# A change to a kernel

A Trainium2 kernel in Tile. Each change is traced through the code before it is run; then its result is given, and at the end why.

## The inputs

From the reference program:

~~~python
D_MODEL = 2048
BATCH = 1
SEQ = 256
DEPTH = 1
D_MIX = D_MODEL
A_HEADS = 4
A_HEAD_DIM = 128
A_VDIM = 2 * A_HEAD_DIM
A_WIDTH = A_HEADS * A_VDIM
Q_BLOCK = 128
M_HEADS = 4
M_QK_DIM = 128
M_VDIM = 256
M_WIDTH = M_HEADS * M_VDIM
M_CHUNK = 128
CONV_K = 4
GATE_CAP = 15.0
D_FF = 256 * ((8 * D_MODEL // 3 + 255) // 256)
EPS = 1e-6
SPLIT_SIZES = [
    A_HEADS * 2 * A_HEAD_DIM,
    A_HEADS * 2 * A_HEAD_DIM,
    A_WIDTH,
    M_HEADS * M_QK_DIM,
    M_HEADS * M_QK_DIM,
    M_WIDTH,
    M_WIDTH,
    M_HEADS,
    M_HEADS,
]
N_IN = sum(SPLIT_SIZES)
kernel_name = 'hymba_style_diffattn_mlstm_macaron'
_drawn_inputs = setup_inputs
def setup_inputs(seed: int = 0) -> dict:
    key = jax.random.key(seed)
    ks = jax.random.split(key, 24)
    f32 = jnp.float32
    def nrm(k, shape, scale):
        return jax.random.normal(k, shape, f32) * scale
    def gain(k, shape):
        return 1.0 + 0.02 * jax.random.normal(k, shape, f32)
    f_bias = jnp.linspace(3.0, 6.0, M_HEADS, dtype=f32)[None, :] + nrm(ks[13], (DEPTH, M_HEADS), 0.1)
    return {
        'x': nrm(ks[0], (BATCH, SEQ, D_MODEL), 1.0),
        'ffn1_norm': gain(ks[1], (DEPTH, D_MODEL)),
        'ffn1_w_gate': nrm(ks[2], (DEPTH, D_MODEL, D_FF), D_MODEL ** -0.5),
        'ffn1_w_up': nrm(ks[3], (DEPTH, D_MODEL, D_FF), D_MODEL ** -0.5),
        'ffn1_w_down': nrm(ks[4], (DEPTH, D_FF, D_MODEL), D_FF ** -0.5),
        'mix_norm': gain(ks[5], (DEPTH, D_MODEL)),
        'w_in': nrm(ks[6], (DEPTH, D_MODEL, N_IN), D_MODEL ** -0.5),
        'lam_q1': nrm(ks[7], (DEPTH, A_HEAD_DIM), 0.1),
        'lam_k1': nrm(ks[8], (DEPTH, A_HEAD_DIM), 0.1),
        'lam_q2': nrm(ks[9], (DEPTH, A_HEAD_DIM), 0.1),
        'lam_k2': nrm(ks[10], (DEPTH, A_HEAD_DIM), 0.1),
        'attn_head_norm': gain(ks[11], (DEPTH, A_HEADS, A_VDIM)),
        'conv_w': nrm(ks[12], (DEPTH, CONV_K, 1, 2 * M_HEADS * M_QK_DIM), CONV_K ** -0.5),
        'conv_b': nrm(ks[14], (DEPTH, 2 * M_HEADS * M_QK_DIM), 0.01),
        'b_igate': nrm(ks[15], (DEPTH, M_HEADS), 0.1),
        'b_fgate': f_bias,
        'mlstm_head_norm': gain(ks[16], (DEPTH, M_HEADS, M_VDIM)),
        'w_out': nrm(ks[17], (DEPTH, D_MIX, D_MODEL), D_MIX ** -0.5),
        'ffn2_norm': gain(ks[18], (DEPTH, D_MODEL)),
        'ffn2_w_gate': nrm(ks[19], (DEPTH, D_MODEL, D_FF), D_MODEL ** -0.5),
        'ffn2_w_up': nrm(ks[20], (DEPTH, D_MODEL, D_FF), D_MODEL ** -0.5),
        'ffn2_w_down': nrm(ks[21], (DEPTH, D_FF, D_MODEL), D_FF ** -0.5),
        'final_norm': gain(ks[22], (D_MODEL,)),
    }
def setup_inputs(seed=0):
    import zlib
    import numpy as np
    out = dict(_drawn_inputs(seed))
    spreads = {}
    factors = {'ffn1_norm': 5.133,
     'mix_norm': 2.869,
     'lam_k1': 3.802,
     'lam_q2': 3.709,
     'attn_head_norm': 142.518,
     'conv_b': 64.0,
     'b_igate': 200.0,
     'mlstm_head_norm': 188.994,
     'ffn2_norm': 28.343,
     'final_norm': 22.564}
    for name, (base, spread) in spreads.items():
        noise = np.random.default_rng([zlib.crc32(name.encode()), seed]).standard_normal(out[name].shape)
        drawn = base * np.exp(spread * noise) if base else spread * noise
        out[name] = __import__('jax').numpy.asarray(drawn.astype(out[name].dtype))
    for name, factor in factors.items():
        out[name] = (out[name] * factor).astype(out[name].dtype)
    return out
~~~

## The kernel

This version passes the check below.

~~~python
import math
from contextlib import ExitStack
import concourse.bass as bass
import concourse.tile as tile
from concourse import mybir
from concourse._compat import with_exitstack
F32 = mybir.dt.float32
F32R = mybir.dt.float32r
BF16 = mybir.dt.bfloat16
AF = mybir.ActivationFunctionType
ALU = mybir.AluOpType
AX = mybir.AxisListType
PSUM = bass.MemoryType.PSUM
P = 128
D = 2048
S = 256
NT = S // P
KD = D // P
F = 5632
KF = F // P
CW = 512
NH = 4
DK = 128
VD = 256
EPS = 1e-6
CAP = 15.0
LAM_INIT = 0.8 - 0.6 * math.exp(0.0)
NEG = -1.0e30
UK = 2
AHEAD = 400
WARM = 8
G_FFN1, G_MIX, G_FFN2, G_CW, G_CB, G_ATT, G_ML = 0, 16, 32, 48, 80, 88, 96
N_PAR = 104
@with_exitstack
def tile_trunk_layer(ctx: ExitStack, tc: tile.TileContext, x, xt, par, bias_if, lamv, fnorm,
                     wg1, wu1, wd1, wqk0, wqk1, wqk2, win, wout, wg2, wu2, wd2, out):
    nc = tc.nc
    const = ctx.enter_context(tc.tile_pool(name="const", bufs=1))
    big = ctx.enter_context(tc.tile_pool(name="big", bufs=1))
    hidp = ctx.enter_context(tc.tile_pool(name="hidp", bufs=22))
    wr = ctx.enter_context(tc.tile_pool(name="wr", bufs=5))
    wsp = ctx.enter_context(tc.tile_pool(name="wsp", bufs=3))
    work = ctx.enter_context(tc.tile_pool(name="work", bufs=2))
    small = ctx.enter_context(tc.tile_pool(name="small", bufs=2))
    ps_acc = ctx.enter_context(tc.tile_pool(name="ps_acc", bufs=4, space=PSUM))
    ps_tr = ctx.enter_context(tc.tile_pool(name="ps_tr", bufs=2, space=PSUM))
    ps_mx = ctx.enter_context(tc.tile_pool(name="ps_mx", bufs=2, space=PSUM))
    wqk = [wqk0, wqk1, wqk2]
    uid = [0]
    def nm(s):
        uid[0] += 1
        return f"{s}_{uid[0]}"
    prm = const.tile([P, N_PAR], F32, name="prm")
    nc.scalar.dma_start(prm, par)
    zeros = const.tile([P, CW], BF16, name="zeros")
    nc.vector.memset(zeros, 0.0)
    nc.scalar.copy(zeros[0:1, 0:1], zeros[0:1, 1:2])
    warm = ps_tr.tile([P, CW], F32, tag="tr", name="warm")
    for _ in range(WARM):
        nc.tensor.matmul(warm, zeros[:, 0:P], zeros, start=True, stop=True)
    ident = const.tile([P, P], F32, name="ident")
    nc.gpsimd.memset(ident, 0.0)
    nc.gpsimd.affine_select(out=ident, in_=ident, compare_op=ALU.not_equal, fill=1.0, base=0,
                            pattern=[[-1, P]], channel_multiplier=1)
    ones = const.tile([P, P], F32, name="ones")
    nc.gpsimd.memset(ones, 1.0)
    upper = const.tile([P, P], F32, name="upper")
    nc.gpsimd.affine_select(out=upper, in_=ones, compare_op=ALU.is_ge, fill=0.0, base=0,
                            pattern=[[1, P]], channel_multiplier=-1)
    mhalf = const.tile([P, 8], F32, name="mhalf")
    nc.gpsimd.memset(mhalf, -0.5)
    ident_b = const.tile([P, P], BF16, name="ident_b")
    nc.vector.tensor_copy(ident_b, ident)
    mask_qk = const.tile([P, P], BF16, name="mask_qk")
    nc.gpsimd.memset(mask_qk, 0.0)
    nc.gpsimd.affine_select(out=mask_qk, in_=mask_qk, compare_op=ALU.is_ge, fill=NEG, base=0,
                            pattern=[[-1, P]], channel_multiplier=1)
    mask_kq = const.tile([P, P], BF16, name="mask_kq")
    nc.gpsimd.memset(mask_kq, 0.0)
    nc.gpsimd.affine_select(out=mask_kq, in_=mask_kq, compare_op=ALU.is_ge, fill=NEG, base=0,
                            pattern=[[1, P]], channel_multiplier=-1)
    nsel = const.tile([NH, NH, P], F32, name="nsel")
    nc.vector.tensor_scalar(nsel, ident[0:NH, 0:NH].unsqueeze(2).to_broadcast([NH, NH, P]),
                            -1.0, None, op0=ALU.mult)
    xres = big.tile([P, NT, D], F32, name="xres")
    def split_gain(src, gcol, hi, lo):
        nc.scalar.activation(hi, src, AF.Copy, scale=prm[:, gcol:gcol + 1])
        nc.vector.scalar_tensor_tensor(lo, src, prm[:, gcol:gcol + 1], hi.bitcast(F32),
                                       op0=ALU.mult, op1=ALU.subtract)
    def split(src, hi, lo):
        nc.scalar.copy(hi, src)
        nc.vector.tensor_tensor(out=lo, in0=src, in1=hi.bitcast(F32), op=ALU.subtract)
    def pair_tiles(pool, tag, shape):
        return (pool.tile(shape, F32R, tag=tag + "h", name=nm(tag + "h")),
                pool.tile(shape, F32R, tag=tag + "l", name=nm(tag + "l")))
    def load_w(src, pieces=1):
        uk, n = src.shape[1], src.shape[2]
        raw = wr.tile([P, uk, n], F32, tag="raw", name=nm("raw"))
        hi = wsp.tile([P, uk, n], F32R, tag="wh", name=nm("wh"))
        lo = wsp.tile([P, uk, n], F32R, tag="wl", name=nm("wl"))
        with tc.high_priority(offset=AHEAD):
            step = uk // pieces
            for t in range(0, uk, step):
                nc.sync.dma_start(raw[:, t:t + step, :], src[:, t:t + step, :])
            for t in range(0, uk, step):
                split(raw[:, t:t + step, :], hi[:, t:t + step, :], lo[:, t:t + step, :])
        return hi, lo
    def mm3(acc, lh, ll, rh, rl, first, last):
        nc.tensor.matmul(acc, lh, rh, start=first, stop=False)
        nc.tensor.matmul(acc, lh, rl, start=False, stop=False)
        nc.tensor.matmul(acc, ll, rh, start=False, stop=last)
    def linear(xp, w, nk, between=None, last_units=1, ahead=None):
        n = w.shape[3]
        accs = [ps_acc.tile([P, CW], F32, tag="acc", name=nm("acc"))[:, 0:n] for _ in range(NT)]
        def products(hb, u, rh, rl):
            sl = slice(hb * P, (hb + 1) * P)
            for t in range(UK):
                k = u * UK + t
                xh, xl = xp[k // 4]
                mm3(accs[hb], xh[:, k % 4, sl], xl[:, k % 4, sl], rh[:, t, :], rl[:, t, :],
                    k == 0, k == nk - 1)
        nu = nk // UK
        tail = []
        for u in range(nu):
            if between is not None and u == between[0]:
                between[1]()
            if ahead is not None:
                ahead(u)
            rh, rl = load_w(w[u], UK if ahead is not None and u == 0 else 1)
            products(0, u, rh, rl)
            if u < nu - last_units:
                products(1, u, rh, rl)
            else:
                tail.append((u, rh, rl))
        for t in tail:
            products(1, *t)
        return accs
    def rsq(ssum, n, div, name):
        v = small.tile([P, n], F32, tag="rsq_v", name=nm("rsqv"))
        nc.vector.tensor_scalar(v, ssum, 1.0 / div, EPS, op0=ALU.mult, op1=ALU.add)
        r = small.tile([P, n], F32, tag=name, name=nm(name))
        nc.gpsimd.tensor_tensor(out=r, in0=v, in1=mhalf[:, 0:n], op=ALU.pow)
        return r
    def square_sum(src, acc, scale=1.0):
        j = work.tile([P, CW], F32, tag="junk", name=nm("junk"), bufs=1)
        nc.scalar.activation(j[:, 0:src.shape[-1]], src, AF.Square, scale=scale, accum_out=acc)
    def finish_norm(parts):
        tot = small.tile([P, NT], F32, tag="tot", name=nm("tot"))
        nc.vector.tensor_reduce(out=tot, in_=parts, axis=AX.X, op=ALU.add)
        return rsq(tot, NT, float(D), "rstd")
    def chunk_to_xt(c, gbase, xp):
        hi, lo = pair_tiles(big, f"xt{c}", [P, 4, S])
        xp[c] = (hi, lo)
        for j in range(0, 4, 2):
            tr = ps_tr.tile([P, 2, S], F32, tag="tr", name=nm("tr"))
            for i in range(2):
                for hb in range(NT):
                    nc.tensor.transpose(tr[:, i, hb * P:(hb + 1) * P],
                                        xres[:, hb, c * CW + (j + i) * P:c * CW + (j + i + 1) * P],
                                        ident)
            for i in range(2):
                split_gain(tr[:, i, :], gbase + 4 * c + j + i, hi[:, j + i, :], lo[:, j + i, :])
    def residual(accs, c, scale, parts):
        for hb in range(NT):
            xs = xres[:, hb, c * CW:(c + 1) * CW]
            nc.vector.scalar_tensor_tensor(xs, accs[hb], scale, xs, op0=ALU.mult, op1=ALU.add)
            square_sum(xs, parts[:, hb, c:c + 1])
    def swiglu(xp, rstd, wg, wu, wd, first_between=None, ahead=None):
        hid = []
        for c in range(F // CW):
            ag = linear(xp, wg[c], KD, first_between if c == 0 else None,
                        ahead=ahead if c == 0 else None)
            r = rstd()
            sg = []
            for hb in range(NT):
                s = work.tile([P, CW], F32, tag="sg", name=nm("sg"))
                nc.scalar.activation(s, ag[hb], AF.Silu, scale=r[:, hb:hb + 1])
                sg.append(s)
            au = linear(xp, wu[c], KD)
            hs = []
            for hb in range(NT):
                h = work.tile([P, CW], F32, tag="hidv", name=nm("hidv"))
                nc.vector.scalar_tensor_tensor(h, au[hb], r[:, hb:hb + 1], sg[hb],
                                               op0=ALU.mult, op1=ALU.mult)
                hs.append(h)
            hi = hidp.tile([P, 4, S], F32R, tag="hid", name=nm("hidh"))
            lo = hidp.tile([P, 4, S], F32R, tag="hid", name=nm("hidl"))
            for j in range(0, 4, 2):
                tr = ps_tr.tile([P, 2, S], F32, tag="tr", name=nm("tr"))
                for i in range(2):
                    for hb in range(NT):
                        nc.tensor.transpose(tr[:, i, hb * P:(hb + 1) * P],
                                            hs[hb][:, (j + i) * P:(j + i + 1) * P], ident)
                split(tr, hi[:, j:j + 2, :], lo[:, j:j + 2, :])
            hid.append((hi, lo))
        return hid
    xp1 = {}
    def load_xt(u):
        k = u * UK
        c, o = k // 4, k % 4
        if o == 0:
            xp1[c] = pair_tiles(big, f"xt{c}", [P, 4, S])
        hi, lo = xp1[c]
        raw = hidp.tile([P, UK, S], F32, tag="hid", name=nm("xraw"))
        with tc.high_priority(offset=AHEAD):
            nc.sync.dma_start(raw, xt[:, k:k + UK, :])
            for t in range(UK):
                split_gain(raw[:, t, :], G_FFN1 + k + t, hi[:, o + t, :], lo[:, o + t, :])
        if u == KD // UK - 1:
            for hb in range(NT):
                nc.sync.dma_start(xres[:, hb, :], x[hb * P:(hb + 1) * P, :])
    parts1 = small.tile([P, NT, 4], F32, tag="parts", name="parts1")
    r1 = {}
    def rstd1():
        if not r1:
            for hb in range(NT):
                for c in range(4):
                    square_sum(xres[:, hb, c * CW:(c + 1) * CW], parts1[:, hb, c:c + 1])
            r1[0] = finish_norm(parts1)
        return r1[0]
    hid = swiglu(xp1, rstd1, wg1, wu1, wd1, ahead=load_xt)
    def mixt(shape, dt=F32, name="mx"):
        return hidp.tile(shape, dt, tag="hid", name=nm(name))
    bif = const.tile([P, 8], F32, name="bif")
    nc.scalar.dma_start(bif, bias_if.partition_broadcast(P))
    lv = mixt([P, 4, P], name="lv")
    nc.scalar.dma_start(lv, lamv.partition_broadcast(P))
    nc.vector.tensor_tensor(out=lv[:, 0:2, :], in0=lv[:, 0:2, :], in1=lv[:, 2:4, :], op=ALU.mult)
    lsum = const.tile([P, 2], F32, name="lsum")
    nc.vector.tensor_reduce(out=lsum, in_=lv[:, 0:2, :], axis=AX.X, op=ALU.add)
    lexp = const.tile([P, 2], F32, name="lexp")
    nc.scalar.activation(lexp, lsum, AF.Exp)
    nlam = const.tile([P, 1], F32, name="nlam")
    nc.vector.tensor_tensor(out=nlam, in0=lexp[:, 1:2], in1=lexp[:, 0:1], op=ALU.subtract)
    nc.vector.tensor_scalar(nlam, nlam, -LAM_INIT, None, op0=ALU.add)
    gatt = const.tile([P, 8], F32, name="gatt")
    nc.vector.tensor_scalar(gatt, prm[:, G_ATT:G_ATT + 8], 1.0 - LAM_INIT, None, op0=ALU.mult)
    parts2 = small.tile([P, NT, 4], F32, tag="parts", name="parts2")
    xp2 = {}
    for c in range(4):
        accs = linear(hid, wd1[c], KF)
        residual(accs, c, 0.5, parts2)
        if c < 3:
            chunk_to_xt(c, G_MIX, xp2)
    rm = {}
    def rstd2():
        if not rm:
            rm[0] = finish_norm(parts2)
        return rm[0]
    def evac(accs, dst):
        r = rstd2()
        for hb in range(NT):
            nc.scalar.activation(dst[hb], accs[hb], AF.Copy, scale=r[:, hb:hb + 1])
    def col_transposes(srcs, nct):
        t = mixt([P, nct, S], name="colT")
        for j in range(0, nct, 2):
            tr = ps_tr.tile([P, 2, S], F32, tag="tr", name=nm("tr"))
            for i in range(2):
                for hb in range(NT):
                    nc.tensor.transpose(tr[:, i, hb * P:(hb + 1) * P],
                                        srcs[hb][:, (j + i) * P:(j + i + 1) * P], ident)
            nc.scalar.copy(t[:, j:j + 2, :], tr)
        return t
    def proj_T(c):
        accs = linear(xp2, win[c], KD)
        t = mixt([P, NT, CW], name="pj")
        evac(accs, [t[:, hb, :] for hb in range(NT)])
        return col_transposes([t[:, hb, :] for hb in range(NT)], 4)
    def conv_silu(src, i0):
        acc = mixt([P, NH, S], name="cv")
        for h in range(NH):
            i = i0 + h
            w = lambda j: prm[:, G_CW + j * 8 + i:G_CW + j * 8 + i + 1]
            a = acc[:, h, :]
            nc.vector.tensor_scalar(a, src[:, h, :], w(3), prm[:, G_CB + i:G_CB + i + 1],
                                    op0=ALU.mult, op1=ALU.add)
            for d in (1, 2, 3):
                nc.vector.scalar_tensor_tensor(a[:, d:], src[:, h, :S - d], w(3 - d), a[:, d:],
                                               op0=ALU.mult, op1=ALU.add)
        o = mixt([P, NH, S], name="cvs")
        nc.scalar.activation(o, acc, AF.Silu)
        return o
    mT = [mixt([P, NH, S], name="mT") for _ in range(2)]
    gp = const.tile([P, NT, 8], F32, name="gp")
    done = 0
    for c, w in enumerate(wqk):
        accs = linear(xp2, w, KD, (6, lambda: chunk_to_xt(3, G_MIX, xp2)) if c == 0 else None)
        off = 8 if c == 0 else 0
        nct = (w.shape[3] - off) // P
        r = rstd2()
        if c == 0:
            for hb in range(NT):
                nc.vector.scalar_tensor_tensor(gp[:, hb, :], accs[hb][:, 0:8], r[:, hb:hb + 1], bif,
                                               op0=ALU.mult, op1=ALU.add)
        t = mixt([P, NT, CW], name="pj")
        evac([a[:, off:] for a in accs], [t[:, hb, 0:nct * P] for hb in range(NT)])
        for j in range(nct):
            i = done + j
            tr = ps_tr.tile([P, S], F32, tag="tr", name=nm("tr"))
            for hb in range(NT):
                nc.tensor.transpose(tr[:, hb * P:(hb + 1) * P], t[:, hb, j * P:(j + 1) * P], ident)
            nc.scalar.copy(mT[i // NH][:, i % NH, :], tr)
        done += nct
    mq = conv_silu(mT[0], 0)
    mk = conv_silu(mT[1], 4)
    def ct(shape, name):
        return const.tile(shape, F32, name=name)
    gt = ct([P, NT, 8], "gt")
    nc.scalar.activation(gt, gp, AF.Tanh, scale=1.0 / CAP)
    ig = ct([P, NT, NH], "ig")
    nc.vector.tensor_scalar(ig, gt[:, :, 0:NH], CAP, None, op0=ALU.mult)
    fg = ct([P, NT, NH], "fg")
    nc.vector.tensor_scalar(fg, gt[:, :, NH:8], CAP, None, op0=ALU.mult)
    fa = ct([P, NT, NH], "fa")
    nc.vector.scalar_tensor_tensor(fa, fg, -1.0, fg, op0=ALU.mult, op1=ALU.max)
    fu = ct([P, NT, NH], "fu")
    nc.scalar.activation(fu, fa, AF.Exp, scale=-1.0)
    fd = ct([P, NT, NH], "fd")
    nc.vector.tensor_scalar(fd, fu, 2.0, None, op0=ALU.add)
    nc.vector.reciprocal(fd, fd)
    fs = ct([P, NT, NH], "fs")
    nc.vector.tensor_tensor(out=fs, in0=fu, in1=fd, op=ALU.mult)
    fs2 = ct([P, NT, NH], "fs2")
    nc.vector.tensor_tensor(out=fs2, in0=fs, in1=fs, op=ALU.mult)
    fq = ct([P, NT, NH], "fq")
    nc.vector.tensor_scalar(fq, fs2, 1.0 / 17.0, None, op0=ALU.mult)
    for n in (15, 13, 11, 9, 7, 5, 3):
        nc.vector.scalar_tensor_tensor(fq, fq, 1.0 / n, fs2, op0=ALU.add, op1=ALU.mult)
    nc.vector.scalar_tensor_tensor(fq, fq, 1.0, fs, op0=ALU.add, op1=ALU.mult)
    lf = ct([P, NT, NH], "lf")
    nc.vector.tensor_scalar(lf, fg, 0.0, None, op0=ALU.min)
    nc.vector.scalar_tensor_tensor(lf, fq, -2.0, lf, op0=ALU.mult, op1=ALU.add)
    mb = ps_mx.tile([P, CW], F32, tag="mx", name="mb")
    lf8 = lf.rearrange("p a b -> p (a b)")
    nc.tensor.matmul(mb[:, 0:8], upper, lf8, start=True, stop=True)
    nc.tensor.matmul(mb[:, 8:16], ones, lf8, start=True, stop=True)
    nc.tensor.matmul(mb[0:NH, 16:17], lf[:, 0, :], ones[:, 0:1], start=True, stop=True)
    bcol = ct([P, 20], "bcol")
    nc.vector.tensor_copy(bcol[:, 0:16], mb[:, 0:16])
    blast = ct([NH, 1], "blast")
    nc.vector.tensor_copy(blast, mb[0:NH, 16:17])
    gcol = ct([P, NT, NH], "gcol")
    nc.vector.tensor_tensor(out=gcol, in0=ig, in1=bcol[:, 0:8].rearrange("p (a b) -> p a b", a=NT),
                            op=ALU.subtract)
    gx = ct([P, NH], "gx")
    nc.vector.tensor_tensor(out=gx, in0=gcol[:, 0, :], in1=bcol[:, 8:12], op=ALU.add)
    mg = ps_mx.tile([P, CW], F32, tag="mx", name="mg")
    for hb in range(NT):
        nc.tensor.transpose(mg[0:NH, hb * P:(hb + 1) * P], gcol[:, hb, :], ident)
    sc = [ct([NH, NT, 64 + P], f"scan{i}") for i in range(2)]
    for b in sc:
        nc.gpsimd.memset(b[:, :, 0:64], NEG)
    nc.vector.tensor_copy(sc[0][:, :, 64:], mg[0:NH, 0:S].rearrange("p (a b) -> p a b", a=NT))
    cur = 0
    for d in (1, 2, 4, 8, 16, 32, 64):
        nc.vector.tensor_tensor(out=sc[1 - cur][:, :, 64:], in0=sc[cur][:, :, 64:],
                                in1=sc[cur][:, :, 64 - d:64 + P - d], op=ALU.max)
        cur = 1 - cur
    smax = sc[cur]
    mrow = ct([NH, S], "mrow")
    nc.vector.tensor_scalar(mrow[:, 0:P], smax[:, 0, 64:], 0.0, None, op0=ALU.max)
    m1 = ct([NH, 1], "m1")
    nc.vector.tensor_tensor(out=m1, in0=mrow[:, P - 1:P], in1=blast, op=ALU.add)
    nc.vector.tensor_scalar(mrow[:, P:S], smax[:, 1, 64:], m1, None, op0=ALU.max)
    mm = ps_mx.tile([P, CW], F32, tag="mx", name="mmc")
    for hb in range(NT):
        nc.tensor.transpose(mm[:, hb * NH:(hb + 1) * NH], mrow[:, hb * P:(hb + 1) * P],
                            ident[0:NH, 0:NH])
    mcol = ct([P, 8], "mcol")
    nc.vector.tensor_tensor(out=mcol, in0=mm[:, 0:8], in1=bcol[:, 0:8], op=ALU.add)
    enm = ct([P, 8], "enm")
    nc.scalar.activation(enm, mcol, AF.Exp, scale=-1.0)
    sws = []
    for h in range(NH):
        rr = ps_mx.tile([P, CW], F32, tag="mx", name=nm("rr"))
        nc.tensor.matmul(rr[:, 0:S], nsel[:, h, :], mrow, start=True, stop=False)
        nc.tensor.matmul(rr[:, 0:P], ident_b, mask_kq, start=False, stop=True)
        nc.tensor.matmul(rr[:, S:S + P], nsel[:, h, :], mrow[:, P:S], start=True, stop=False)
        nc.tensor.matmul(rr[:, S:S + P], ident_b, mask_kq, start=False, stop=True)
        e = mixt([P, 3 * P], name="dec")
        nc.scalar.activation(e[:, 0:P], rr[:, 0:P], AF.Exp, bias=gcol[:, 0, h:h + 1])
        nc.scalar.activation(e[:, P:S], rr[:, P:S], AF.Exp, bias=gx[:, h:h + 1])
        nc.scalar.activation(e[:, S:S + P], rr[:, S:S + P], AF.Exp, bias=gcol[:, 1, h:h + 1])
        st = ps_mx.tile([P, CW], F32, tag="mx", name=nm("st"))
        nc.tensor.matmul(st[:, 0:S], mk[:, h, 0:P], mq[:, h, :], start=True, stop=True)
        nc.tensor.matmul(st[:, S:S + P], mk[:, h, P:S], mq[:, h, P:S], start=True, stop=True)
        nc.vector.scalar_tensor_tensor(e, st[:, 0:3 * P], DK ** -0.5, e, op0=ALU.mult, op1=ALU.mult)
        sws.append(e)
    def proj_tok(c0):
        ts = [mixt([P, 2, CW], name="pt") for _ in range(NT)]
        for j in range(2):
            accs = linear(xp2, win[c0 + j], KD)
            evac(accs, [ts[hb][:, j, :] for hb in range(NT)])
        return [t.rearrange("p a b -> p (a b)") for t in ts]
    mv = proj_tok(0)
    den8 = ct([P, NT, NH], "den8")
    hms = [mixt([P, NH, VD], name="hm") for _ in range(NT)]
    for h in range(NH):
        for hb in range(NT):
            ps = ps_mx.tile([P, CW], F32, tag="mx", name=nm("num"))
            if hb == 0:
                ops = [(sws[h][:, 0:P], mv[0])]
            else:
                ops = [(sws[h][:, P:S], mv[0]), (sws[h][:, S:S + P], mv[1])]
            for n, (l, v) in enumerate(ops):
                nc.tensor.matmul(ps[:, 0:VD], l, v[:, h * VD:(h + 1) * VD], start=n == 0,
                                 stop=n == len(ops) - 1)
            for n, (l, v) in enumerate(ops):
                nc.tensor.matmul(ps[:, VD:VD + 1], l, ones[:, 0:1], start=n == 0,
                                 stop=n == len(ops) - 1)
            nc.vector.tensor_copy(hms[hb][:, h, :], ps[:, 0:VD])
            nc.vector.tensor_copy(den8[:, hb, h:h + 1], ps[:, VD:VD + 1])
    dd = ct([P, 8], "dd")
    den8f = den8.rearrange("p a b -> p (a b)")
    nc.vector.scalar_tensor_tensor(dd, den8f, -1.0, den8f, op0=ALU.mult, op1=ALU.max)
    nc.vector.tensor_tensor(out=dd, in0=dd, in1=enm, op=ALU.max)
    nc.vector.reciprocal(dd, dd)
    ssm = ct([P, 8], "ssm")
    for hb in range(NT):
        for h in range(NH):
            i = hb * NH + h
            square_sum(hms[hb][:, h, :], ssm[:, i:i + 1], scale=dd[:, i:i + 1])
    rmh = rsq(ssm, 8, float(VD), "rmh")
    fm = ct([P, 8], "fm")
    nc.vector.tensor_tensor(out=fm, in0=rmh, in1=dd, op=ALU.mult)
    qT, kT = [], []
    for g in range(2):
        qT.append(proj_T(2 + g))
        kT.append(proj_T(4 + g))
    sca = DK ** -0.5
    wts = []
    for h in range(NH):
        q, k, o = qT[h // 2], kT[h // 2], 2 * (h % 2)
        mx = small.tile([P, 4], F32, tag="amx", name=nm("amx"))
        sm = small.tile([P, 4], F32, tag="asm", name=nm("asm"))
        e = mixt([P, 2, 3 * P], name="aexp")
        for hb in range(NT):
            n = (hb + 1) * P
            ps = ps_mx.tile([P, 2, S], F32, tag="mx", name=nm("sc"))
            for c in range(2):
                nc.tensor.matmul(ps[:, c, 0:n], q[:, o + c, hb * P:(hb + 1) * P], k[:, o + c, 0:n],
                                 start=True, stop=False)
                nc.tensor.matmul(ps[:, c, n - P:n], ident_b, mask_qk, start=False, stop=True)
            m = mx[:, 2 * hb:2 * hb + 2]
            nc.vector.tensor_reduce(out=m, in_=ps[:, :, 0:n], axis=AX.X, op=ALU.max)
            nc.vector.tensor_scalar(m, m, -sca, None, op0=ALU.mult)
            for c in range(2):
                nc.scalar.activation(e[:, c, hb * P:hb * P + n], ps[:, c, 0:n], AF.Exp, scale=sca,
                                     bias=mx[:, 2 * hb + c:2 * hb + c + 1],
                                     accum_out=sm[:, 2 * hb + c:2 * hb + c + 1])
        nc.vector.reciprocal(sm, sm)
        w = mixt([P, 3 * P], name="aw")
        for hb in range(NT):
            n = (hb + 1) * P
            nl = small.tile([P, 1], F32, tag="nl", name=nm("nl"))
            nc.vector.tensor_tensor(out=nl, in0=sm[:, 2 * hb + 1:2 * hb + 2], in1=nlam, op=ALU.mult)
            sl = slice(hb * P, hb * P + n)
            nc.vector.tensor_scalar(w[:, sl], e[:, 1, sl], nl, None, op0=ALU.mult)
            nc.vector.scalar_tensor_tensor(w[:, sl], e[:, 0, sl], sm[:, 2 * hb:2 * hb + 1], w[:, sl],
                                           op0=ALU.mult, op1=ALU.add)
        tr = ps_tr.tile([P, CW], F32, tag="tr", name=nm("tr"))
        for b in range(3):
            nc.tensor.transpose(tr[:, b * P:(b + 1) * P], w[:, b * P:(b + 1) * P], ident)
        wt = mixt([P, 3 * P], name="awT")
        nc.vector.tensor_copy(wt, tr[:, 0:3 * P])
        wts.append(wt)
    yT = []
    def y_tiles():
        yT.append((mixt([P, 4, S], F32R, "yh"), mixt([P, 4, S], F32R, "yl")))
        return yT[-1]
    def y_transposes(halves, kt, gain):
        hi, lo = yT[kt // 4]
        tr = ps_tr.tile([P, 2, S], F32, tag="tr", name=nm("tr"))
        for i in range(2):
            for hb in range(NT):
                nc.tensor.transpose(tr[:, i, hb * P:(hb + 1) * P], halves[hb][:, i * P:(i + 1) * P],
                                    ident)
        for i in range(2):
            j = (kt + i) % 4
            g = gain[:, (kt + i) % 8:(kt + i) % 8 + 1]
            nc.scalar.activation(hi[:, j, :], tr[:, i, :], AF.Copy, scale=g)
            nc.vector.scalar_tensor_tensor(lo[:, j, :], tr[:, i, :], g, hi[:, j, :].bitcast(F32),
                                           op0=ALU.mult, op1=ALU.subtract)
    av = proj_tok(6)
    for h in range(NH):
        if h % 2 == 0:
            y_tiles()
        ps = ps_mx.tile([P, NT, VD], F32, tag="mx", name=nm("av"))
        vs = [v[:, h * VD:(h + 1) * VD] for v in av]
        nc.tensor.matmul(ps[:, 0, :], wts[h][:, 0:P], vs[0], start=True, stop=True)
        nc.tensor.matmul(ps[:, 1, :], wts[h][:, P:S], vs[0], start=True, stop=False)
        nc.tensor.matmul(ps[:, 1, :], wts[h][:, S:S + P], vs[1], start=False, stop=True)
        ss = small.tile([P, NT], F32, tag="ssa", name=nm("ssa"))
        for hb in range(NT):
            square_sum(ps[:, hb, :], ss[:, hb:hb + 1])
        ra = rsq(ss, NT, float(VD), "ra")
        y = mixt([P, NT, VD], name="ya")
        for hb in range(NT):
            nc.vector.tensor_scalar(y[:, hb, :], ps[:, hb, :], ra[:, hb:hb + 1], None, op0=ALU.mult)
        y_transposes([y[:, hb, :] for hb in range(NT)], 2 * h, gatt)
    r = rstd2()
    for j in range(2):
        accs = linear(xp2, win[8 + j], KD)
        y_tiles()
        sg = mixt([P, NT, CW], name="og")
        for hb in range(NT):
            nc.scalar.activation(sg[:, hb, :], accs[hb], AF.Sigmoid, scale=r[:, hb:hb + 1])
        for i in range(2):
            h = 2 * j + i
            y = mixt([P, NT, VD], name="yb")
            for hb in range(NT):
                n = hb * NH + h
                nc.vector.scalar_tensor_tensor(y[:, hb, :], hms[hb][:, h, :], fm[:, n:n + 1],
                                               sg[:, hb, i * VD:(i + 1) * VD],
                                               op0=ALU.mult, op1=ALU.mult)
            y_transposes([y[:, hb, :] for hb in range(NT)], 8 + 2 * h, prm[:, G_ML:G_ML + 8])
    parts3 = small.tile([P, NT, 4], F32, tag="parts", name="parts3")
    xp3 = {}
    for c in range(4):
        accs = linear(yT, wout[c], KD)
        residual(accs, c, 1.0, parts3)
        if c < 3:
            chunk_to_xt(c, G_FFN2, xp3)
    r3 = {}
    def rstd3():
        if not r3:
            r3[0] = finish_norm(parts3)
        return r3[0]
    hid = swiglu(xp3, rstd3, wg2, wu2, wd2, first_between=(6, lambda: chunk_to_xt(3, G_FFN2, xp3)))
    fn = [big.tile([P, 2, CW], F32, tag=f"xt{i}h", name=f"fn{i}") for i in range(2)]
    for i in range(2):
        nc.scalar.dma_start(fn[i], fnorm[i * 1024:(i + 1) * 1024].partition_broadcast(P))
    parts4 = [small.tile([P, 4], F32, tag=f"parts4{hb}", name=f"parts4{hb}") for hb in range(NT)]
    def store(hb):
        tot = small.tile([P, 1], F32, tag="tot4", name=nm("tot"))
        nc.vector.tensor_reduce(out=tot, in_=parts4[hb], axis=AX.X, op=ALU.add)
        r = rsq(tot, 1, float(D), "rstd4")
        for c in (0, 3, 1, 2):
            xs = xres[:, hb, c * CW:(c + 1) * CW]
            if c == 0 or c == 2:
                nc.scalar.activation(xs, xs, AF.Copy, scale=r)
            elif c == 1:
                nc.vector.tensor_scalar(xs, xs, r, None, op0=ALU.mult)
            else:
                nc.vector.scalar_tensor_tensor(xs, xs, r, fn[1][:, 1, :], op0=ALU.mult, op1=ALU.mult)
            (nc.sync if c % 2 else nc.scalar).dma_start(out[hb * P:(hb + 1) * P, c * CW:(c + 1) * CW], xs)
    for c in range(4):
        accs = linear(hid, wd2[c], KF, last_units=3 if c == 3 else 1)
        for hb in range(NT):
            xs = xres[:, hb, c * CW:(c + 1) * CW]
            nc.vector.scalar_tensor_tensor(xs, accs[hb], 0.5, xs, op0=ALU.mult, op1=ALU.add)
            square_sum(xs, parts4[hb][:, c:c + 1])
            if c < 3:
                nc.vector.tensor_tensor(out=xs, in0=xs, in1=fn[c // 2][:, c % 2, :], op=ALU.mult)
            else:
                store(hb)
def kernel(**inputs):
    import numpy as np
    import concourse.bacc as bacc
    from concourse.bass_utils import run_bass_kernel_spmd
    a = {k: np.asarray(v) for k, v in inputs.items()}
    def chunks(w, cw=CW):
        k, n = w.shape
        return np.ascontiguousarray(
            w.reshape(k // (UK * P), UK, P, n // cw, cw).transpose(3, 0, 2, 1, 4))
    x = np.ascontiguousarray(a["x"][0])
    win = a["w_in"][0]
    rows = [a["ffn1_norm"][0].reshape(16, P), a["mix_norm"][0].reshape(16, P),
            a["ffn2_norm"][0].reshape(16, P), a["conv_w"][0].reshape(32, P),
            a["conv_b"][0].reshape(8, P), a["attn_head_norm"][0].reshape(8, P),
            a["mlstm_head_norm"][0].reshape(8, P)]
    arrays = {
        "x": x,
        "xt": np.ascontiguousarray(x.reshape(S, KD, P).transpose(2, 1, 0)),
        "par": np.ascontiguousarray(np.concatenate(rows, axis=0).T),
        "bias_if": np.concatenate([a["b_igate"][0], a["b_fgate"][0]]),
        "lamv": np.concatenate([a["lam_q1"][0], a["lam_q2"][0], a["lam_k1"][0], a["lam_k2"][0]]),
        "fnorm": np.ascontiguousarray(a["final_norm"]),
        "wg1": chunks(a["ffn1_w_gate"][0]),
        "wu1": chunks(a["ffn1_w_up"][0]),
        "wd1": chunks(a["ffn1_w_down"][0]),
        "wqk0": chunks(np.concatenate([win[:, 6144:], win[:, 3072:3456]], axis=1), 392)[0],
        "wqk1": chunks(win[:, 3456:3840], 384)[0],
        "wqk2": chunks(win[:, 3840:4096], 256)[0],
        "win": chunks(np.concatenate([win[:, 4096:5120], win[:, 0:3072], win[:, 5120:6144]], axis=1)),
        "wout": chunks(a["w_out"][0]),
        "wg2": chunks(a["ffn2_w_gate"][0]),
        "wu2": chunks(a["ffn2_w_up"][0]),
        "wd2": chunks(a["ffn2_w_down"][0]),
    }
    nc = bacc.Bacc("TRN2", target_bir_lowering=False, num_devices=1)
    feed, args = {}, []
    for name, v in arrays.items():
        feed[f"in_{name}_dram"] = v
        args.append(nc.dram_tensor(f"in_{name}_dram", v.shape, mybir.dt.from_np(v.dtype),
                                   kind="ExternalInput").ap())
    args.append(nc.dram_tensor("out_0_dram", (S, D), F32, kind="ExternalOutput").ap())
    with tile.TileContext(nc) as tc:
        tile_trunk_layer(tc, *args)
    r = run_bass_kernel_spmd(nc, [feed], core_ids=[0])
    return r.results[0]["out_0_dram"].reshape(1, S, D)
~~~

## The check

Each version is built for the chip and then run in the instruction-level simulator with its race detector on. The run must end, and the outputs must be finite and agree with the reference within bounds. A version can fail by a data race, a semaphore race, a deadlock, NaN or inf, wrong values, a read of memory that it has not written, or a refusal by the build. The simulator fills memory that was never written with NaN and refuses most reads of bytes that still belong to an earlier tile. Tile gives a tile its slot at its first write; tiles of one tag take their slots in the order in which the code first writes them, while other ready work may be reordered; a deadlock over slots is found when the kernel is built. The race detector takes semaphore waits and drains, with what follows from them, as order. Queue order serves between TensorE's matmuls and transposes, except in the row-tile case below; on another engine it does not order a compute instruction's write after an earlier compute instruction's read, whatever the distance. It also counts as data races, when nothing orders them, two engines on one PSUM bank and 32-partition quadrant, reads included; two matmuls from different row tiles of one tiling mode into one bank and quadrant; and two Pool instructions in which different Q7 cores both read or both write the same 16 partitions, the cores being counted from each operand's start partition. A wait on an engine's compute instruction covers its earlier compute instructions. Most reads of SBUF or PSUM bytes last written under another tensor's name are refused, padding included.

## Change 1, to the kernel above

~~~diff
--- before.py
+++ after.py
@@ -28,6 +28,7 @@
 NEG = -1.0e30
 UK = 2
 AHEAD = 400
+XLATE = 45
 WARM = 8
 G_FFN1, G_MIX, G_FFN2, G_CW, G_CB, G_ATT, G_ML = 0, 16, 32, 48, 80, 88, 96
 N_PAR = 104
@@ -54,7 +55,9 @@
     nc.scalar.dma_start(prm, par)
     zeros = const.tile([P, CW], BF16, name="zeros")
     nc.vector.memset(zeros, 0.0)
-    nc.scalar.copy(zeros[0:1, 0:1], zeros[0:1, 1:2])
+    touch = const.tile([1, 2], F32, name="touch")
+    nc.vector.memset(touch, 0.0)
+    nc.scalar.copy(touch[:, 0:1], touch[:, 1:2])
     warm = ps_tr.tile([P, CW], F32, tag="tr", name="warm")
     for _ in range(WARM):
         nc.tensor.matmul(warm, zeros[:, 0:P], zeros, start=True, stop=True)
@@ -109,7 +112,7 @@
         nc.tensor.matmul(acc, lh, rh, start=first, stop=False)
         nc.tensor.matmul(acc, lh, rl, start=False, stop=False)
         nc.tensor.matmul(acc, ll, rh, start=False, stop=last)
-    def linear(xp, w, nk, between=None, last_units=1, ahead=None):
+    def linear(xp, w, nk, between=None, last_units=1, ahead=None, first_pieces=1):
         n = w.shape[3]
         accs = [ps_acc.tile([P, CW], F32, tag="acc", name=nm("acc"))[:, 0:n] for _ in range(NT)]
         def products(hb, u, rh, rl):
@@ -126,7 +129,7 @@
                 between[1]()
             if ahead is not None:
                 ahead(u)
-            rh, rl = load_w(w[u], UK if ahead is not None and u == 0 else 1)
+            rh, rl = load_w(w[u], first_pieces if u == 0 else 1)
             products(0, u, rh, rl)
             if u < nu - last_units:
                 products(1, u, rh, rl)
@@ -169,7 +172,8 @@
         hid = []
         for c in range(F // CW):
             ag = linear(xp, wg[c], KD, first_between if c == 0 else None,
-                        ahead=ahead if c == 0 else None)
+                        ahead=ahead if c == 0 else None,
+                        first_pieces=UK if c == 0 and ahead is not None else 1)
             r = rstd()
             sg = []
             for hb in range(NT):
@@ -206,8 +210,9 @@
             nc.sync.dma_start(raw, xt[:, k:k + UK, :])
             for t in range(UK):
                 split_gain(raw[:, t, :], G_FFN1 + k + t, hi[:, o + t, :], lo[:, o + t, :])
-        if u == KD // UK - 1:
-            for hb in range(NT):
+        if u >= KD // UK - NT:
+            hb = u - (KD // UK - NT)
+            with tc.high_priority(offset=AHEAD - XLATE):
                 nc.sync.dma_start(xres[:, hb, :], x[hb * P:(hb + 1) * P, :])
     parts1 = small.tile([P, NT, 4], F32, tag="parts", name="parts1")
     r1 = {}
~~~

### Trace

1. Hunks in order.
 - Constants: adds `XLATE = 45`, a Python number that touches no memory.
 - Start-up: removes the ScalarE copy inside `zeros`. Adds const tile `touch` [1, 2] F32 (8 bytes a partition), a VectorE memset of it, and a ScalarE copy from `touch[:, 1:2]` to `touch[:, 0:1]`.
 - `linear` signature: new argument `first_pieces=1`.
 - `linear` body: the `load_w` piece count becomes `first_pieces if u == 0 else 1`. It touches tags `raw`, `wh`, `wl`.
 - `swiglu`: passes `first_pieces=UK if c == 0 and ahead is not None else 1`.
 - `load_xt`: the two loads of `x` into `xres`, formerly both at u == 7 and at ordinary priority, become one at u == 6 and one at u == 7, under `tc.high_priority(offset=AHEAD - XLATE)`.

2. `touch`: who writes it before it is read? `nc.vector.memset(touch, 0.0)` covers both elements of partition 0. `nc.scalar.copy(touch[:, 0:1], touch[:, 1:2])` then reads element 1 and writes element 0. Both accesses carry the name `touch`. The read after the memset's write, and the write after it, cross from VectorE to ScalarE, and Tile records both and places a wait. The copy's own read and write are disjoint words, bytes 4 to 7 and 0 to 3. Nothing else names `touch`. The operands are fp32 in SBUF at multiples of 4 bytes, one partition starting at the tile's own start, and both engines may read and write SBUF. This closes on the memset line.

3. What did the removed copy order or provide? The old line read element 1 of `zeros` and wrote element 0 of row 0, with value 0.0 either way. The warm matmuls `nc.tensor.matmul(warm, zeros[:, 0:P], zeros, start=True, stop=True)` used to depend on the memset and on that copy. Now they depend only on `nc.vector.memset(zeros, 0.0)`, which writes all 128 partitions and all 512 bf16 columns. Could a matmul now read `zeros` unordered? No: the only writer left is the memset, and the TensorE read depends on it across engines. All eight matmuls write the same `warm` tile on one engine with full-array operands, so there are no differing row tiles. Nothing else touches `zeros`. The removal takes away one writer and one wait that served only that writer.

4. Neighbours of the new instructions. VectorE runs the memset of `zeros`, then the memset of `touch`, then later `tensor_copy(ident_b, ident)`. These are separate tiles with no overlap. ScalarE has the `prm` DMA issue before and `split_gain` activations after, none of which touches `touch`.

5. Space. The `const` pool has bufs=1 and every tile there has its own name, so `touch` takes a slot of its own. The large parts per partition are: `xres` 16384, eight `xt` tiles of 4096 = 32768, `hidp` 22 × 4096 = 90112, `wr` 5 × 4096 = 20480, `wsp` 2 × 3 × 4096 = 24576, `work` 2048 + 4096 + 4096 = 10240. That makes 194560. The const tiles are about 10748 unpadded (`prm` 416, `zeros` 1024, three fp32 squares 1536, three bf16 squares 768, `nsel` 2048, scans 3072, `mrow` 1024, `mhalf` 32 and about 828 of small ones). The `small` pool is about 900 at 32-byte slots. The sum is near 206400 against about 208 KiB, about 6.4 KB free. Even if each small tile is padded to 128 bytes, the sum comes to about 212224, and `touch` adds 128, giving 212352, still below. PSUM stays at 4 + 2 + 2 = 8 banks, with no new tile there.

6. `first_pieces`: does any call load differently? In the first `swiglu`, `ahead=load_xt`. At c = 0 the gate call gets UK = 2; for u = 0 `load_w(w[0], 2)` gives step = 2 // 2 = 1, so t = 0 and 1, two DMAs and two splits covering `raw[:, 0:1]` and `raw[:, 1:2]`. For u = 1 to 7 it is one piece, step 2. At c = 1 to 10, `ahead` is None and the value is 1. The `wu[c]` calls take the default 1. In the second `swiglu`, `ahead` is None, so 1. The old expression gave 2 exactly when `ahead is not None and u == 0`, which is the same set of calls. The calls for `wqk`, `win`, `wout`, `wd1` and `wd2` take the default. The instructions traced are identical.

7. `load_xt` by hand. nk = KD = 16 and UK = 2, so nu = 8 and u runs 0 to 7. KD // UK − NT = 8 − 2 = 6.
 - u = 0: k = 0, c = 0, o = 0; pair tiles for chunk 0; 0 >= 6 is false, so no `x` load.
 - u = 3: k = 6, c = 1, o = 2; no `x` load.
 - u = 6: k = 12, c = 3, o = 0; hb = 0, `xres[:, 0, :]` from rows 0 to 127.
 - u = 7: k = 14, c = 3, o = 2; hb = 1, `xres[:, 1, :]` from rows 128 to 255.

 Both halves are written once, with [128, 2048] fp32 on each side, in bounds. `hb` is local to `load_xt`, so no outer loop variable is disturbed. `AHEAD - XLATE` is 355, a positive offset, and the block follows the earlier priority block rather than nesting in it.

8. Are all reads of `xres` after both loads in the trace? The first reader is `square_sum(xres[:, hb, c * CW:(c + 1) * CW], ...)` in `rstd1`, called as `r = rstd()` after `linear` for the gate has returned, hence after u = 7. Next comes `residual` in the `wd1` loop, then `chunk_to_xt`. The dependence is recorded from tile accesses in code order, so each `square_sum` waits for its half's DMA. The two DMAs may land in either order, since the Trainium skill's DMA page says DMAs issued from one engine are not ordered. They write disjoint halves, and each reader needs the completion of the DMA that wrote its bytes. Tile generates those waits.

9. Can the raised priority lift an `x` load above something it must follow? `xres` has its own name in a bufs=1 pool and has no access before this load, so there is no WAR, no WAW and no slot to wait for. The DMA source `x` is an input that nobody writes. At its earliest it would be issued at kernel start, which is legal.

10. Can it deadlock the sync queue? That queue also carries `raw` loads for `wr` (5 slots) and xt loads into tag `hid` (22 slots), which may wait for a slot. The moved DMA waits for no slot and for no earlier access to `xres`, so standing in front of these it only delays them. Standing behind a blocked load, it would matter only if that load's slot release needed `xres`. The releases of `raw` come from `split`, and those of the xt `raw` from `split_gain`; neither reads `xres`. The gate products need `xp1` and the weights only. The first reader of `xres` feeds `sg`, needed to free the gate accumulators: there are 4 `acc` buffers, the gate takes 2 and the up projection 2. Up-weight loads standing before the `x` load would need `wh`/`wl` slots, freed by up-projection matmuls into the other two accumulators, without `xres`. The higher priority moves the `x` load away from such a position anyway. No cycle forms.

11. Arithmetic. The same values reach `xres`, `zeros` and all weights, and no operation on the output path changes form.

12. Weighing. No step left a fault. The riskiest new access is the prioritised, split write of `xres` at u = 6 and 7. It is closed by the index line `hb = u - (KD // UK - NT)`, which covers 0 and 1 exactly, and by `r = rstd()` being traced after both. The next riskiest is `touch`, closed by its full memset. The forecast is that the version builds, runs and agrees with the reference.

Verdict before the run: it passes the check (chance of passing: 96 in 100).

### Result

The version passed the check.

## Why change 1 passed

A near version read memory that it had not written, or went out of bounds:

~~~text
RuntimeError: Attempt to read data for sbuf tensor xres_124 (id: 16) accessed memory that's uninitialized
~~~

From that version to this one:

~~~diff
--- before.py
+++ after.py
@@ -29,4 +29,5 @@
 UK = 2
 AHEAD = 400
+XLATE = 45
 WARM = 8
 G_FFN1, G_MIX, G_FFN2, G_CW, G_CB, G_ATT, G_ML = 0, 16, 32, 48, 80, 88, 96
@@ -55,5 +56,7 @@
     zeros = const.tile([P, CW], BF16, name="zeros")
     nc.vector.memset(zeros, 0.0)
-    nc.scalar.copy(zeros[0:1, 0:1], zeros[0:1, 1:2])
+    touch = const.tile([1, 2], F32, name="touch")
+    nc.vector.memset(touch, 0.0)
+    nc.scalar.copy(touch[:, 0:1], touch[:, 1:2])
     warm = ps_tr.tile([P, CW], F32, tag="tr", name="warm")
     for _ in range(WARM):
@@ -166,10 +169,10 @@
             nc.vector.scalar_tensor_tensor(xs, accs[hb], scale, xs, op0=ALU.mult, op1=ALU.add)
             square_sum(xs, parts[:, hb, c:c + 1])
-    def swiglu(xp, rstd, wg, wu, wd, first_between=None, ahead=(None, None)):
+    def swiglu(xp, rstd, wg, wu, wd, first_between=None, ahead=None):
         hid = []
         for c in range(F // CW):
             ag = linear(xp, wg[c], KD, first_between if c == 0 else None,
-                        ahead=ahead[0] if c == 0 else None,
-                        first_pieces=UK if c == 0 and ahead[0] is not None else 1)
+                        ahead=ahead if c == 0 else None,
+                        first_pieces=UK if c == 0 and ahead is not None else 1)
             r = rstd()
             sg = []
@@ -178,5 +181,5 @@
                 nc.scalar.activation(s, ag[hb], AF.Silu, scale=r[:, hb:hb + 1])
                 sg.append(s)
-            au = linear(xp, wu[c], KD, ahead=ahead[1] if c == 0 else None)
+            au = linear(xp, wu[c], KD)
             hs = []
             for hb in range(NT):
@@ -208,8 +211,7 @@
             for t in range(UK):
                 split_gain(raw[:, t, :], G_FFN1 + k + t, hi[:, o + t, :], lo[:, o + t, :])
-    def load_x(u):
-        if u in (1, 3):
-            hb = u // 2
-            with tc.high_priority(offset=AHEAD):
+        if u >= KD // UK - NT:
+            hb = u - (KD // UK - NT)
+            with tc.high_priority(offset=AHEAD - XLATE):
                 nc.sync.dma_start(xres[:, hb, :], x[hb * P:(hb + 1) * P, :])
     parts1 = small.tile([P, NT, 4], F32, tag="parts", name="parts1")
@@ -222,5 +224,5 @@
             r1[0] = finish_norm(parts1)
         return r1[0]
-    hid = swiglu(xp1, rstd1, wg1, wu1, wd1, ahead=(load_xt, load_x))
+    hid = swiglu(xp1, rstd1, wg1, wu1, wd1, ahead=load_xt)
     def mixt(shape, dt=F32, name="mx"):
         return hidp.tile(shape, dt, tag="hid", name=nm(name))
~~~

Tile links a read only to writes that the code traces before it. The place most exposed is therefore the moved `nc.sync.dma_start(xres[:, hb, :], ...)`. Its first reader is `square_sum(xres[:, hb, c * CW:(c + 1) * CW], ...)` in `rstd1`, called by `r = rstd()` once the first gate `linear` has returned.

In this version `ahead=load_xt` runs inside that gate `linear`. With `if u >= KD // UK - NT`, u = 6 gives hb = 0 and u = 7 gives hb = 1, so both halves have a recorded writer before `rstd()`, and every square sum waits for its DMA. Raised priority cannot undo that edge, and the DMA itself has no predecessor in `xres`.

The near version put the loads in `load_x`, passed as `ahead[1]` to `au = linear(xp, wu[c], KD, ...)`. That call follows `r = rstd()`, so the square sums were traced with no earlier write and nothing made them wait. High priority supplies no dependency. The message names `xres_124` as uninitialized. It does not name the reading instruction; a `square_sum` in `rstd1` is likely. The deciding rule comes from the code's order and Tile's tracking by access history, and the message agrees.

On a chip. No chip run of this version is shown, and a pass in the simulator leaves that open.

The trace in hindsight. The forecast was right. Steps 7 and 8 decided it: both halves are loaded at u = 6 and 7, and `rstd()` is traced afterwards. Step 5 is false in one total: "the sum comes to about 212224". At 128-byte padding the const tiles take 13568, the `small` pool 3584 and the large parts 194560, which makes 211712; with `touch` it is 211840, not 212352. Both stay under about 212,800, so the finding stands. The result settles the space doubt of step 5 and the slot-cycle doubt of step 10, since the build completed.

To carry over. When a load is moved into a callback or another call, list the Python order of the load against the first traced read of its tile. A scheduling priority does not create the missing write-to-read edge.
